# A change to a kernel

A Trainium2 kernel in raw Bass. Each change is traced through the code before it is run; then its result is given, and at the end why.

## The inputs

From the reference program:

~~~python
D_MODEL = 1024
BATCH = 1
SEQ = 512
DEPTH = 2
DEC_BATCH = 1
DEC_SEQ = 512
PAST_LEN = 128
GRID_W = 64
EPS = 1e-6
MLA_HEADS = 8
QK_NOPE = 64
QK_ROPE = 32
V_DIM = 64
Q_LORA = 256
KV_LORA = 256
ROPE_THETA = 10000.0
ATTN_BLOCK = 128
MLA_WIDTH = MLA_HEADS * V_DIM
NA_HEADS = 8
NA_DIM = 64
NA_WIN_H = 8
NA_WIN_W = 16
NA_WIDTH = NA_HEADS * NA_DIM
MIX0_WIDTH = MLA_WIDTH + NA_WIDTH
IN0_SIZES = (Q_LORA, KV_LORA, QK_ROPE, NA_WIDTH, NA_WIDTH, NA_WIDTH, MIX0_WIDTH)
IN0_WIDTH = sum(IN0_SIZES)
ML_HEADS = 4
ML_INNER = 2 * D_MODEL
ML_DIM = ML_INNER // ML_HEADS
ML_CONV = 5
QKV_BLOCK = 4
QKV_NB = ML_INNER // QKV_BLOCK
ML_CHUNK = 128
N_EVEN = (DEPTH + 1) // 2
N_ODD = DEPTH // 2
kernel_name = 'hybrid_mla_natten_mlstm_encoder'
~~~

The reference program's inputs, by name, type and shape:

~~~text
x_prompt: float32 [1, 512, 1024]
x_sample: float32 [1, 512, 1024]
c_prompt: float32 [1, 1024]
c_sample: float32 [1, 1024]
g_norm: float32 [2, 1024]
w_ada: float32 [2, 1024, 3072]
b_ada: float32 [2, 3072]
g_final: float32 [1024]
w_in0: float32 [1, 1024, 3104]
g_qlat: float32 [1, 256]
g_kvlat: float32 [1, 256]
w_uq: float32 [1, 256, 768]
w_ukv: float32 [1, 256, 1024]
na_rpb: float32 [1, 8, 15, 31]
w_out0: float32 [1, 1024, 1024]
w_in1: float32 [1, 1024, 4096]
conv_w: float32 [1, 5, 2048]
conv_b: float32 [1, 2048]
w_q: float32 [1, 512, 4, 4]
w_k: float32 [1, 512, 4, 4]
w_v: float32 [1, 512, 4, 4]
w_gate: float32 [1, 6144, 16]
b_gate: float32 [1, 16]
g_mh: float32 [1, 2048]
skip: float32 [1, 2048]
w_out1: float32 [1, 2048, 1024]
~~~

## The kernel

This version passes the check below. Parts that the changes do not touch are left out, as marked.

~~~python
import concourse.bass as bass
from concourse import mybir
F32 = mybir.dt.float32
F32R = mybir.dt.float32r
ALU = mybir.AluOpType
ACT = mybir.ActivationFunctionType
AX = mybir.AxisListType
P = 128
D = 1024
T = 512
G = 2
DC = D // P
TM = T // P
EPS = 1e-6
LAT = 256
HEADS = 8
# ... lines 17 to 19 left out
GRID_W = 64
ROWS = T // GRID_W
WIN_W = 16
INNER = 2048
IC = INNER // P
ML_H = 4
HC = IC // ML_H
ML_D = INNER // ML_H
TAPS = 5
NEG = -1e30
RPB_R, RPB_C = 15, 31
PADW = 128
BANDS = 14
VA = dict(c=(0, 16), gn=(16, 32), bada=(32, 80), gfin=(80, 88), gq=(88, 90), gkv=(90, 92), convb=(92, 108))
VB = dict(convw=(0, 80), gmh=(80, 96), skip=(96, 112))
CONST = {}
_at = 0
for _n, _w in (("ident", P), ("perm", P), ("ones", P), ("cos", T), ("sin", T), ("dmf", P), ("dmb", P),
               ("sel", 8 * P), ("band", GRID_W), ("blk", 32), ("mf", 1), ("mb", 1), ("eps", 1), ("one", 1), ("mhalf", 1)):
    CONST[_n] = (_at, _at + _w)
    _at += _w
CONST_W = _at
B_LAT, B_NAQK, B_NAV, B_KR = 0, 4, 12, 16
B_GATE, B_OUT0 = 17, 25
B_XM, B_Z, B_OUT1 = 33, 49, 65
B_END = 81
SLOTS = 3
# ... lines 47 to 52 stand in the diff
        if name not in sems:
            sems[name] = nc.alloc_semaphore(name)
        return sems[name]
    free = [0]
    nc.alloc_sbuf_tensor("arena", [P, 53200], F32)
    arena_at = nc.sbuf_base - 4 * 53200
    def take(n, at=None):
        lo = free[0] if at is None else at
        if at is None:
            free[0] += (n + 7) // 8 * 8
        assert lo + n <= 53200, (lo, n)
        return nc.alloc_sbuf_tensor_at(f"at_{lo}_{n}", [P, n], F32, offset=arena_at + 4 * lo)[:, :]
    def chunks(ap, w):
        return ap.rearrange("p (c w) -> p c w", w=w)
    def take_r(name, n, at=None):
        lo = free[0] if at is None else at
# ... lines 69 to 72 left out
    const = take(CONST_W)
    def cst(name, rows=P):
        a, b = CONST[name]
        return const[0:rows, a:b]
    ident = cst("ident")
# ... lines 78 to 81 left out
    rsg = take(TM)
    modg = take(2 * 24).rearrange("p (l c) -> p l c", l=2)
    sclg = take(2 * DC).rearrange("p (l c) -> p l c", l=2)
    bif = take(2)
    Gt = chunks(take(IC * P), P)
# ... lines 87 to 99 stand in the diff
        free[0] = LAYER
    at_layer()
    rowsA, rowsB = take(P), take(P)
    siluc = take(DC * G)
    padt = take(PADW)
    rpbt = take(32)
    Araw = take(3 * 64).rearrange("p (w c i) -> p w c i", w=3, i=4)
    X = take(3 * IC * P).rearrange("p (w c m) -> p w c m", w=3, m=P)
    wg = chunks(take(3 * IC * 16), 16)
# ... lines 109 to 113 left out
    PROLOGUE_END = free[0]
# ... lines 115 to 129 left out
    k_lo = free[0]
# ... lines 131 to 134 left out
    rinv = take(64)
    q_lo = free[0]
    qcat = chunks(take(8 * T), T)
    otok = chunks(take(4 * D), D)
    sg0 = chunks(take(2 * T, at=LAYER), T)
    otmp = chunks(take(2 * T, at=LAYER + 2 * T), T)
    o_lo = q_lo + 8 * T
    xin = chunks(take(4 * D, at=o_lo), D)
    assert PROLOGUE_END <= o_lo
    t0 = chunks(take(3 * T, at=o_lo), T)
    t1 = chunks(take(3 * T, at=o_lo + 3 * T), T)
    lsq = chunks(take(4 * T, at=q_lo), T)
    dg = take(T, at=q_lo)
    navT = chunks(take(2 * T, at=n_lo + 3 * 4 * T + 8 * T), T)
    lnl = chunks(take(2 * T, at=q_lo + 4 * T), T)
    lrs = chunks(take(2 * T, at=q_lo + 6 * T), T)
    qpe = chunks(take(2 * T, at=o_lo + 6 * T), T)
    def pair(name, hi_at, lo_at, n=DC):
        return (chunks(take_r(name + "_hi", n * T, at=hi_at), T), chunks(take_r(name + "_lo", n * T, at=lo_at), T))
    h_A = pair("h_a", k_lo, o_lo)
    h_D = pair("h_d", n_lo, n_lo + DC * T)
    o_D = pair("o_d", n_lo + 2 * DC * T, q_lo)
    assert n_lo + 3 * DC * T <= q_lo
    at_layer()
# ... lines 159 to 190 stand in the diff
        return PS[n][:, :]
    def va(name, n=0):
        return vecA[:, VA[name][0] + n:VA[name][0] + n + 1]
    def vb(name, n=0):
        return vecB[:, VB[name][0] + n:VB[name][0] + n + 1]
    def w_src(b):
        def cut(w, lo, n=P):
            return w[:, lo:lo + n].rearrange("(k p) n -> p k n", p=P)
# ... lines 199 to 218 left out
    def act_split_first(act, b):
        act.wait_ge(sem("w_first"), 16 * SLOTS)
        act.activation(whi[:, b], wring[:, b], ACT.Copy).then_inc(sem("w_hi_first"), 1)
    def dve_split_first(dve, b):
        dve.wait_ge(sem("w_hi_first"), b + 1)
        dve.tensor_tensor(wlo[:, b], wring[:, b], whi[:, b].bitcast(F32), ALU.subtract).then_inc(sem("w_lo_first"), 1)
    def wait_split(pe, b):
        if b < PAIRS:
            pe.wait_ge(sem("w_lo_first"), PAIRS)
        else:
            pe.wait_ge(sem("w_lo"), b + 1 - PAIRS)
    def act_split(act, b):
        if b >= B_END:
            return
        if b < SLOTS:
            act.wait_ge(sem("w_first"), 16 * SLOTS)
        else:
            act.wait_ge(sem(f"w_in{b % SLOTS}"), 16 * (b // SLOTS))
        act.wait_ge(sem("blk_done"), b - PAIRS + 1)
        act.activation(whi[:, b % PAIRS], wring[:, b % SLOTS], ACT.Copy).then_inc(sem("w_hi"), 1)
# ... lines 239 to 243 left out
            .then_inc(sem("w_lo"), 1)
    ADA = 2 * DC
    with nc.Block() as block:
# ... lines 247 to 263 left out
        def _(pool):
# ... lines 265 to 274 left out
            lo = GRID_W - WIN_W
# ... lines 276 to 290 left out
            pool.tensor_tensor(flat, flat, cst("mhalf").to_broadcast([P, TM * G]), ALU.pow).then_inc(sem("p_rsx"), 1)
        @block.vector
        def _(dve):
# ... lines 294 to 299 left out
            def mod_columns(dve, l):
                dve.wait_ge(sem("p_modT"), l + 1)
                lo = VA["bada"][0] + 24 * l
# ... lines 303 to 332 left out
            lo = VA["gn"][0]
# ... lines 334 to 357 left out
        def _(pe):
            def ada(l, between=None):
# ... lines 360 to 362 left out
                for k in range(DC):
                    b = DC * l + k
                    pe.wait_ge(sem(f"p_w{b % 4}"), 16 * (b // 4 + 1))
                    for n in range(6):
                        lo = 32 * (n % 4)
# ... lines 368 to 387 left out
            def ada_T(l):
                pe.wait_ge(sem("p_modrow"), 6 * (l + 1))
                for c in range(3 * DC):
                    at = G * c
# ... lines 392 to 403 left out
    def stream_weights(sp, consumed_to):
        while streamed[0] < min(consumed_to + PAIRS + SLOTS, B_END):
            b = streamed[0]
            if b - SLOTS >= PAIRS:
                sp.wait_ge(sem("w_lo"), b - SLOTS + 1 - PAIRS)
            sp.dma_start(wring[:, b % SLOTS], w_src(b)).then_inc(sem(f"w_in{b % SLOTS}"), 16)
            streamed[0] += 1
    def three(pe, o, stationary, moving, first, final):
        pe.matmul(o, stationary[0], moving[0], start=first, stop=False)
        pe.matmul(o, stationary[0], moving[1], start=False, stop=False)
        return pe.matmul(o, stationary[1], moving[0], start=False, stop=final)
# ... lines 415 to 424 left out
        pe.matmul(ps(bank), cst("ones"), acc, start=True, stop=False)
        pe.wait_ge(sem("sq_done"), DC * n)
        pe.matmul(ps(bank), cst("ones"), sqb[:, (DC - 1) % 2], start=False, stop=True).then_inc(sem("ms_full"), 1)
    def act_rstd(act, n, bank, ln_t):
        act.activation(warm, cst("one"), ACT.Ln).then_inc(sem("warm"), 1)
        act.wait_ge(sem("ms_full"), n)
        act.activation(ln_t, ps(bank), ACT.Ln, bias=cst("eps"), scale=1.0 / D).then_inc(sem("ln_done"), 1)
        act.wait_ge(sem("ln_done"), n)
        act.activation(rstd, ln_t, ACT.Exp, scale=-0.5).then_inc(sem("rstd_done"), 1)
# ... lines 434 to 444 left out
                dve.wait_ge(sem("h_hi"), DC * n + k + 1)
# ... lines 446 to 452 left out
            act.activation(h[0][:, c], htmp[:, c % 2], ACT.Identity, bias=modg[:, l, c:c + 1]).then_inc(sem("h_hi"), 1)
# ... lines 454 to 463 left out
                last.then_inc(sem("blk_done"), 1)
# ... lines 465 to 469 left out
        last.then_inc(sem("blk_done"), 1)
# ... lines 471 to 475 left out
    with nc.Fori(0, G) as g:
        with nc.Block() as block:
            @block.sync
            def _(sp):
                stream_weights(sp, 3)
                for k in range(2):
                    for dst, w, a, e in ((uq[:, k, 0:512], w_uq, 0, NOPE), (uq[:, k, 512:768], w_uq, NOPE, QK),
                                         (ukv[:, k, 0:512], w_ukv, 0, NOPE), (ukv[:, k, 512:1024], w_ukv, NOPE, NOPE + VD)):
                        src = w[k * P:(k + 1) * P, :].rearrange("p (h d) -> p h d", h=HEADS)[:, :, a:e]
# ... lines 485 to 492 left out
                        pe.matmul(ps(4), cst("ones"), dg, start=True, stop=True).then_inc(sem("rs_full"), 1)
# ... lines 494 to 514 left out
                                last = pe.matmul(ps(5 + n), cst("ones"), lsq[:, 2 * n + c], start=(c == 0), stop=(c == 1))
# ... lines 516 to 527 left out
            def evacuate(copy, b):
                src = ps(b % 4)
# ... lines 530 to 573 left out
                    dve.wait_ge(sem("blk_done"), b + 1)
# ... lines 575 to 601 left out
                            act.activation(lnl[:, n], ps(5 + n), ACT.Ln, bias=cst("eps"), scale=1.0 / LAT)\
# ... lines 603 to 606 left out
                    act.wait_ge(sem("blk_done"), b + 1)
# ... lines 608 to 613 left out
        with nc.Block() as block:
# ... lines 615 to 630 left out
            def _(dve):
# ... lines 632 to 639 left out
                for h in range(HEADS):
                    k, lo = h // 4, 32 * (h % 4)
# ... lines 642 to 698 left out
        UN = 2 * HEADS * TM
        with nc.Block() as block:
            SB = (0, 1, 6, 7)
            LT, LV = 2, 4
            @block.sync
            def _(sp):
                for h in range(HEADS):
                    if h >= 2:
                        sp.wait_ge(sem("c_bias"), TM * (h - 1))
                    for rr in range(2):
                        src = bass.AP(tensor=rpb_pad.tensor, offset=h * RPB_R * PADW + (1 - rr) * PADW,
# ... lines 710 to 756 left out
            def _(dve):
                for i in range(UN + LV):
                    if i < UN:
                        u, m = divmod(i, TM)
                        dve.wait_ge(sem("c_s"), i + 1)
                        src = ps(SB[i % 4])
                        if u >= HEADS:
# ... lines 764 to 770 left out
                            bias = T2[:, h % 2].rearrange("p (e k) -> p e k", k=GRID_W)[:, e:e + ROWS, ::-1]
# ... lines 772 to 774 left out
                            src = sb[:, i % 2]
# ... lines 776 to 786 left out
            def _(act):
                for i in range(UN + LT):
                    if i < UN:
# ... lines 790 to 792 left out
                        src = ps(SB[i % 4]) if i < UN // 2 else sb[:, i % 2]
                        act.activation(Pt[:, i % 3], src, ACT.Exp, bias=nmx[:, i:i + 1],
                                       accum_out=rsum[:, i:i + 1]).then_inc(sem("c_exp"), 1)
# ... lines 796 to 815 left out
                        last.then_inc(sem("blk_done"), 1)
# ... lines 817 to 823 left out
                        last = pe.matmul(ps(0)[:, m:m + 1], part[:, m * P:(m + 1) * P], cst("ones")[:, 0:1],
                                         start=(k == 0), stop=(k == 1))
# ... lines 826 to 830 left out
                    dve.wait_ge(sem("blk_done"), b0 + kblocks * (j + 1))
# ... lines 832 to 845 left out
        with nc.Block() as block:
# ... lines 847 to 869 left out
                    act.wait_ge(sem("blk_done"), B_GATE + c + 1)
# ... lines 871 to 876 left out
            def _(dve):
                dve_h(dve, 1, 0, h_D)
                for c in range(DC):
# ... lines 880 to 882 left out
                    dve.tensor_tensor(otmp[:, c % 2], ps(c % 2), sg0[:, c % 2], ALU.mult).then_inc(sem("d_tmp"), 1)
# ... lines 884 to 888 left out
        E_BANK, GATE_BANK = 4, 7
# ... lines 890 to 899 left out
        def act_up(act):
            act_rstd(act, 1, 0, lnv1)
            act_h(act, 2, 1, h_E)
            for c in range(IC + 1):
                if c < IC:
                    act.wait_ge(sem("blk_done"), B_XM + c + 1)
                    act.activation(xm[:, c], ps(E_BANK + c % 3), ACT.Copy).then_inc(sem("e_xm"), 1)
                    act_split(act, B_XM + c + PAIRS)
                if c >= 1:
                    act.wait_ge(sem("e_conv"), TAPS * c)
                    act.activation(xc[:, c - 1], yconv[:, (c - 1) % 2], ACT.Silu, bias=va("convb", c - 1))\
                        .then_inc(sem("e_xc"), 1)
        def dve_up(dve):
            dve.wait_ge(sem("rstd_done"), 2)
            dve_h(dve, 2, 1, h_E)
            for c in range(IC):
                src, y = ps(E_BANK + c % 3), yconv[:, c % 2]
                dve_split(dve, B_XM + c + PAIRS)
                dve.wait_ge(sem("e_xm"), c + 1)
                if c >= 2:
                    dve.wait_ge(sem("e_xc"), c - 1)
                dve.tensor_scalar(y, src, vb("convw", 2 * IC + c), None, ALU.mult).then_inc(sem("e_conv"), 1)
                for n, t in enumerate((0, 1, 3, 4)):
                    d = t - 2
                    lo, hi = max(0, -d), T - max(0, d)
# ... lines 925 to 931 stand in the diff
                last = pe.matmul(ps(GATE_BANK)[0:40], Weff[:, 2 * c + a], src[:, c],
# ... lines 933 to 953 stand in the diff
                n[0] += 1
                ins.then_inc(sem("f_dve"), 1)
                dve.wait_ge(sem("f_dve"), n[0])
            def blend(o, fwd, bwd):
                link(dve.tensor_scalar(o, fwd, cst("mf", 8), None, ALU.mult))
                link(dve.scalar_tensor_tensor(o, bwd, cst("mb", 8), o, ALU.mult, ALU.add))
            dve.memset(gOnes, 1.0)
            dve.wait_ge(sem("f_pre"), 1)
            link(dve.tensor_scalar(gF, ps(GATE_BANK)[32:40], bif[0:8, 1:2], None, ALU.add))
            dve.scalar_tensor_tensor(gE, gF, -1.0, gF, ALU.mult, ALU.max).then_inc(sem("f_abs"), 1)
            dve.tensor_scalar(gI, ps(GATE_BANK)[0:8], bif[0:8, 0:1], None, ALU.add).then_inc(sem("f_gI"), 1)
# ... lines 965 to 1143 stand in the diff
                def link(ins):
# ... lines 1145 to 1211 stand in the diff
            @block.sync
            def _(sp):
                stream_weights(sp, B_END)
                sp.wait_ge(sem("blk_done"), B_OUT1)
                for m in range(TM):
                    sp.dma_start(xin[:, m], xs[G - 1, m * P:(m + 1) * P, :]).then_inc(sem("x_in"), 16)
                sp.wait_ge(sem("w_lo"), B_END - PAIRS)
# ... lines 1219 to 1234 left out
            def _(act):
                act_h(act, 3, 1, h_E)
                for c in range(IC):
                    act.wait_ge(sem("blk_done"), B_Z + c + 1)
                    act.activation(sg1[:, c % 2], ps(1 + c % 3), ACT.Silu).then_inc(sem("h_sg"), 1)
                    act_split(act, B_Z + c + PAIRS)
                    act.wait_ge(sem("h_tmp"), c + 1)
                    act.activation(u_H[0][:, c], utmp[:, c % 2], ACT.Copy).then_inc(sem("h_uhi"), 1)
                h_act(act)
            @block.vector
            def _(dve):
                dve_h(dve, 3, 1, h_E)
                for c in range(IC):
# ... lines 1248 to 1254 stand in the diff
                        .then_inc(sem("h_u"), 1)
                h_dve(dve)
        with nc.Block() as block:
            def bank(n):
                return ps(1 + n % 7)
            @block.scalar
            def _(act):
                act.activation(warm, cst("one"), ACT.Ln).then_inc(sem("warm"), 1)
                act.wait_ge(sem("ms_full"), 2)
                act.activation(lnv1[:, 0:TM], ps(0)[:, 0:TM], ACT.Ln, bias=cst("eps"), scale=1.0 / D)\
                    .then_inc(sem("i_ln"), 1)
                act.wait_ge(sem("i_ln"), 1)
                act.activation(yrs, lnv1[:, 0:TM], ACT.Exp, scale=-0.5).then_inc(sem("i_rs"), 1)
# ... lines 1268 to 1305 left out
def constants():
# ... lines 1307 to 1326 left out
    sel = np.zeros((8, 8, P))
# ... lines 1328 to 1331 left out
    lo = np.clip(col - WIN_W // 2, 0, GRID_W - WIN_W)
# ... lines 1333 to 1369 left out
~~~

## The check

Each version is built for the chip and then run in the instruction-level simulator with its race detector on. The run must end, and the outputs must be finite and agree with the reference within bounds. A version can fail by a data race, a semaphore race, a deadlock, NaN or inf, wrong values, a read of memory that it has not written, or a refusal by the build. The simulator fills memory that was never written with NaN and refuses most reads of bytes that still belong to an earlier tile.

## Change 1, to the kernel above

~~~diff
--- before.py
+++ after.py
@@ -47,6 +47,7 @@
 PAIRS = 2
 def trunk(nc, xs, vec_srcs, w_ada, w_in0, w_uq, w_ukv, rpb, w_out0, w_in1, w_q, w_k, w_v, w_gate, b_gate,
           w_out1, const_in, out):
+    a_rows = nc.dram_tensor("a_rows", (2 * ML_H, T), F32, kind="Internal").ap()
     rpb_pad = nc.dram_tensor("rpb_pad", (HEADS * RPB_R, PADW), F32, kind="Internal").ap()
     sems = {}
     def sem(name):
@@ -87,13 +88,16 @@
     BDv = chunks(take(IC * P), P)
     Weff = chunks(take(2 * IC * 40), 40)
     xT = chunks(take(DC * T), T)
+    htmp_lo = free[0]
     htmp = chunks(take(2 * T), T)
     rstd = take(T)
     yrs = take(TM)
     warm = take(1)
     whi = take_r("w_hi", PAIRS * DC * P).rearrange("p (s k n) -> p s k n", s=PAIRS, k=DC)
     wlo = take_r("w_lo", PAIRS * DC * P).rearrange("p (s k n) -> p s k n", s=PAIRS, k=DC)
+    ring_lo = free[0]
     wring = take(SLOTS * DC * P).rearrange("p (s k n) -> p s k n", s=SLOTS, k=DC)
+    acc_lo = free[0]
     acc = take(T)
     LAYER = free[0]
     def at_layer():
@@ -159,32 +163,32 @@
     xm = chunks(take(IC * T), T)
     xc = chunks(take(IC * T), T)
     L1 = free[0]
+    h_E = pair("h_e", L1, L1 + DC * T)
+    free[0] = L1 + 2 * DC * T
+    yconv = chunks(take(2 * T), T)
     sq1 = chunks(take(2 * T), T)
     lnv1 = take(T)
     utmp = chunks(take(2 * T), T)
-    yconv = chunks(take(2 * T), T)
     sg1 = chunks(take(2 * T), T)
-    h_E = pair("h_e", free[0], free[0] + DC * T)
     u_H = pair("u_h", LAYER, LAYER + IC * T, n=IC)
-    assert free[0] + 2 * DC * T <= 53200
-    free[0] = L1
-    Vt = chunks(take(4 * T), T)
-    kk = chunks(take(4 * T), T)
-    Pd = take(2 * 1280)
-    Dm = chunks(take(4 * T), T)
-    Mm = chunks(take(2 * T), T)
-    nf = take(T)
-    hs = chunks(take(4 * T), T)
-    denr = take(T)
-    mrow = take(T)
+    Vs = pair("v_g", L1, L1 + 4 * T, n=4)
+    kks = pair("kk_g", L1 + 8 * T, L1 + 12 * T, n=4)
+    pts = pair("pt_g", L1 + 8 * T, L1 + 12 * T, n=4)
+    Pn = chunks(take(4 * T, at=L1 + 16 * T), T)
+    gA = take(T, at=L1 + 20 * T)[0:8, :]
+    xcs = pair("xc_g", L1 + 21 * T, L1 + 25 * T, n=4)
+    assert L1 + 29 * T <= 53200
+    Dm = chunks(take(4 * T, at=ring_lo), T)
+    Am = chunks(take(2 * T, at=ring_lo + 4 * T), T)
+    Abc = chunks(take(2 * T, at=htmp_lo), T)
+    g_rows = [take(T, at=L1 + (16 + n) * T) for n in range(4)] + [take(T, at=ring_lo + n * T) for n in range(2)]
+    free[0] = acc_lo
     cols = take(64).rearrange("p (m k r) -> p m k r", m=4, k=2)
-    den = take(8)
+    den = chunks(take(8), 2)
     bnst = take(4 * 6)
     mv = take(8).rearrange("p (m k) -> p m k", k=2)
-    hrs = take(4)
-    hln = take(4)
-    free[0] = L1
-    g_rows = [take(T, at=L1 + T * (8 + n)) for n in range(14)]
+    hrs = take(8)
+    hln = take(8)
     yst = chunks(take(4 * D, at=LAYER), D)
     PS = [nc.alloc_psum_tensor(f"ps{n}", [P, T], F32) for n in range(8)]
     def ps(n):
@@ -925,7 +929,7 @@
                     dve.wait_ge(sem("e_conv"), TAPS * c + n + 1)
                     dve.scalar_tensor_tensor(y[:, lo:hi], src[:, lo + d:hi + d], vb("convw", t * IC + c),
                                              y[:, lo:hi], ALU.mult, ALU.add).then_inc(sem("e_conv"), 1)
-        (gI, gF, gE, gL, gLF, gOnes, gBf, gBr, gB, gA, gMf, gMr, gBM, gFl) = [r[0:8, :] for r in g_rows]
+        gI, gF, gE, gB, gR, gOnes = [r[0:8, :] for r in g_rows]
         def pe_gates(pe, c):
             pe.wait_ge(sem("e_xc"), c + 1)
             for a, src in ((0, xc), (1, xm)):
@@ -933,21 +937,14 @@
                                  start=(c == 0 and a == 0), stop=(c == IC - 1 and a == 1))
             if c == IC - 1:
                 last.then_inc(sem("f_pre"), 1)
-        def pe_gate_columns(pe):
-            pe.wait_ge(sem("f_fl"), 1)
-            for m in range(TM):
-                pe.transpose(ps(3)[:, 16 * m:16 * m + 8], gA[:, m * P:(m + 1) * P], ident[0:8, 0:8])
-                last = pe.transpose(ps(3)[:, 16 * m + 8:16 * m + 16], gFl[:, m * P:(m + 1) * P], ident[0:8, 0:8])
-            last.then_inc(sem("f_cols"), 1)
-            pe.wait_ge(sem("f_colc"), 1)
         def act_gates(act):
             act.wait_ge(sem("f_abs"), 1)
             act.activation(gE, gE, ACT.Exp, scale=-1.0).then_inc(sem("f_act"), 1)
             act.wait_ge(sem("f_act"), 1)
-            act.activation(gL, gE, ACT.Ln, bias=cst("one", 8)).then_inc(sem("f_act"), 1)
+            act.activation(gE, gE, ACT.Ln, bias=cst("one", 8)).then_inc(sem("f_act"), 1)
         def act_floor(act):
             act.wait_ge(sem("f_bm"), 1)
-            act.activation(gFl, gBM, ACT.Exp, scale=-1.0).then_inc(sem("f_fl"), 1)
+            act.activation(gE, gE, ACT.Exp, scale=-1.0).then_inc(sem("f_fl"), 1)
         def dve_gates(dve, meanwhile):
             n = [0]
             def link(ins):
@@ -965,179 +962,231 @@
             meanwhile()
             dve.wait_ge(sem("f_gI"), 1)
             dve.wait_ge(sem("f_act"), 2)
-            link(dve.scalar_tensor_tensor(gLF, gF, 0.0, gL, ALU.min, ALU.subtract))
-            dve.tensor_tensor_scan(gBf, gOnes, gLF, 0.0, ALU.mult, ALU.add)
-            link(dve.tensor_tensor_scan(gBr[:, ::-1], gOnes, gLF[:, ::-1], 0.0, ALU.mult, ALU.add))
-            blend(gB, gBf, gBr)
+            link(dve.scalar_tensor_tensor(gF, gF, 0.0, gE, ALU.min, ALU.subtract))
+            dve.tensor_tensor_scan(gB, gOnes, gF, 0.0, ALU.mult, ALU.add)
+            link(dve.tensor_tensor_scan(gR[:, ::-1], gOnes, gF[:, ::-1], 0.0, ALU.mult, ALU.add))
+            blend(gB, gB, gR)
             link(dve.tensor_tensor(gA, gI, gB, ALU.subtract))
-            dve.tensor_tensor_scan(gMf, gOnes, gA, 0.0, ALU.mult, ALU.max)
-            link(dve.tensor_tensor_scan(gMr[:, ::-1], gOnes, gA[:, ::-1], 0.0, ALU.mult, ALU.max))
-            blend(mrow[0:8, :], gMf, gMr)
-            dve.tensor_tensor(gBM, gB, mrow[0:8, :], ALU.add).then_inc(sem("f_bm"), 1)
+            dve.sem_inc(sem("f_a"), 1)
+            dve.tensor_tensor_scan(gI, gOnes, gA, 0.0, ALU.mult, ALU.max)
+            link(dve.tensor_tensor_scan(gR[:, ::-1], gOnes, gA[:, ::-1], 0.0, ALU.mult, ALU.max))
+            blend(gI, gI, gR)
+            dve.tensor_tensor(gE, gB, gI, ALU.add).then_inc(sem("f_bm"), 1)
             dve.wait_ge(sem("f_cols"), 1)
-            dve.tensor_copy(cols.rearrange("p m k r -> p (m k r)"), ps(3)[:, 0:64]).then_inc(sem("f_colc"), 1)
-        OFF = ((0, 512, 896, 1152), (0, 128, 384, 768))
-        def span(d, j):
-            return (j * P, T) if d == 0 else (0, (j + 1) * P)
-        def Pw(d, j):
-            lo, hi = span(d, j)
-            return Pd[:, 1280 * d + OFF[d][j]:1280 * d + OFF[d][j] + hi - lo]
+            src = ps(4)[:, 0:64].rearrange("p (m k r) -> p m k r", m=4, k=2)
+            dve.tensor_scalar(cols[:, :, 0], src[:, :, 0], -1.0, None, ALU.mult).then_inc(sem("f_colc"), 1)
+            dve.tensor_copy(cols[:, :, 1], src[:, :, 1]).then_inc(sem("f_colc"), 1)
+        def reach(d, i):
+            return (0, (i + 1) * P) if d == 0 else (i * P, T)
         with nc.Block() as block:
             @block.sync
             def _(sp):
-                stream_weights(sp, B_Z)
+                stream_weights(sp, B_Z - SLOTS)
+                sp.wait_ge(sem("f_a"), 1)
+                sp.dma_start(a_rows, gA).then_inc(sem("g_ar"), 16)
+                sp.wait_ge(sem("g_ar"), 16)
+                for h in range(ML_H):
+                    if h == 0:
+                        sp.wait_ge(sem("e_xc"), IC)
+                    else:
+                        sp.wait_ge(sem("g_D"), 14 * h)
+                        sp.wait_ge(sem("g_Am"), 2 * h)
+                    for d in range(2):
+                        r = 4 * d + h
+                        sp.dma_start(Abc[:, d], a_rows[r:r + 1, :].to_broadcast([P, T])).then_inc(sem("g_ab"), 16)
             @block.gpsimd
             def _(pool):
+                def split_x(h, c):
+                    n = h * HC + c
+                    pool.wait_ge(sem("e_xc"), n + 1)
+                    if h == 0 and c == 0:
+                        pool.wait_ge(sem("h_hi"), 3 * DC)
+                    if h > 0:
+                        pool.wait_ge(sem("g_s"), 4 * h)
+                    pool.tensor_copy(xcs[0][:, c], xc[:, n]).then_inc(sem("g_xh"), 1)
+                    pool.wait_ge(sem("g_xh"), n + 1)
+                    pool.tensor_tensor(xcs[1][:, c], xc[:, n], xcs[0][:, c].bitcast(F32), ALU.subtract)\
+                        .then_inc(sem("g_xs"), 1)
+                def masked(h):
+                    pool.wait_ge(sem("g_ab"), 32 * (h + 1))
+                    if h > 0:
+                        pool.wait_ge(sem("g_D"), 14 * h)
+                    else:
+                        pool.wait_ge(sem("w_lo"), B_Z)
+                    for d in range(2):
+                        mask = cst("dmf" if d else "dmb").unsqueeze(1).to_broadcast([P, TM, P])
+                        pool.tensor_tensor(chunks(Am[:, d], P), chunks(Abc[:, d], P), mask, ALU.subtract)\
+                            .then_inc(sem("g_Am"), 1)
+                def norm_factors(h, m):
+                    n = 4 * h + m
+                    pool.wait_ge(sem("g_mv"), n + 1)
+                    pool.tensor_scalar(hln[:, m:m + 1], mv[:, m, 1:2], cst("eps"), None, ALU.add).then_inc(sem("g_ln"), 1)
+                    pool.wait_ge(sem("g_ln"), n + 1)
+                    pool.tensor_tensor(hrs[:, m:m + 1], hln[:, m:m + 1], cst("mhalf"), ALU.pow).then_inc(sem("g_rp"), 1)
+                    pool.wait_ge(sem("g_rp"), n + 1)
+                    pool.tensor_scalar(hrs[:, 4 + m:5 + m], mv[:, m, 0:1], hrs[:, m:m + 1], -1.0, ALU.mult, ALU.mult)\
+                        .then_inc(sem("g_rs"), 1)
+                for c in range(HC):
+                    split_x(0, c)
+                masked(0)
+                for c in range(HC):
+                    split_x(1, c)
+                masked(1)
                 for h in range(ML_H):
-                    pool.wait_ge(sem("g_s"), 4 * h + 4)
+                    for c in range(HC):
+                        if h + 2 < ML_H:
+                            split_x(h + 2, c)
+                        norm_factors(h, c)
                     for c in range(HC):
                         n = h * HC + c
+                        pool.wait_ge(sem("g_kf"), n + 1)
                         pool.tensor_scalar(xc[:, n], xc[:, n], vb("skip", n), None, ALU.mult)\
                             .then_inc(sem("g_skx"), 1)
-                    pool.wait_ge(sem("g_mv"), 4 * h + 4)
-                    pool.tensor_scalar(hln, mv[:, :, 1], cst("eps"), None, ALU.add).then_inc(sem("g_ln"), 1)
-                    pool.wait_ge(sem("g_ln"), h + 1)
-                    pool.tensor_tensor(hrs, hln, cst("mhalf").to_broadcast([P, TM]), ALU.pow).then_inc(sem("g_rs"), 1)
+                    if h + 2 < ML_H:
+                        masked(h + 2)
             @block.tensor
             def _(pe):
-                def prep(h):
-                    for n in range(8):
-                        if h == 0 and n == 4:
-                            pe_gates(pe, IC - 2)
-                            pe_gates(pe, IC - 1)
-                        if h == 0 and n >= 2:
-                            if n - 2 < 4:
-                                pe.wait_ge(sem("g_v"), n - 1)
-                            else:
-                                pe.wait_ge(sem("g_kk"), n - 5)
-                        if h > 0:
-                            if n < 2:
-                                if h >= 2:
-                                    pe.wait_ge(sem("g_u"), HC * (h - 2) + 3 + n)
-                                else:
-                                    pe.wait_ge(sem("g_kk"), 3 + n)
-                            elif n < 6:
-                                pe.wait_ge(sem("g_v"), 4 * h + n - 1)
-                            else:
-                                pe.wait_ge(sem("g_kk"), 4 * h + n - 5)
-                        o = ps(n % 2)
-                        if n < 4:
-                            for c in range(HC):
-                                last = pe.matmul(o[:, c * P:(c + 1) * P], xm[:, h * HC + c, n * P:(n + 1) * P],
-                                                 BDv[:, h * HC + c], start=True, stop=True)
-                            last.then_inc(sem("g_vf"), 1)
+                def keys(h):
+                    for c in range(HC):
+                        n = h * HC + c
+                        if h == 1:
+                            pe.wait_ge(sem("f_gI"), 1)
+                        elif h > 1:
+                            pe.wait_ge(sem("g_hn"), 4 * (h - 2) + c + 1)
+                        pe.wait_ge(sem("e_xc"), n + 1)
+                        pe.matmul(ps(c + (4 if h else 0)), Gt[:, n], xc[:, n], start=True, stop=True)\
+                            .then_inc(sem("g_kf"), 1)
+                def token_values(h):
+                    for n in range(TM):
+                        if h == 0:
+                            pe.wait_ge(sem("g_kk"), n + 1)
+                        elif h + 1 < ML_H:
+                            pe.wait_ge(sem("g_kk"), 4 * (h + 1) + n + 1)
                         else:
-                            c = h * HC + n - 4
-                            pe.matmul(o, Gt[:, c], xc[:, c], start=True, stop=True).then_inc(sem("g_kf"), 1)
-                def maxima(h):
-                    for d in range(2):
-                        if h > 0:
-                            pe.wait_ge(sem("g_D"), 14 * h)
-                            pe.wait_ge(sem("g_den"), h)
-                        r = 4 * d + h
-                        lo = CONST["sel"][0] + r * P
-                        last = pe.matmul(ps(2 + d), const[0:8, lo:lo + P], mrow[0:8, :], start=True, stop=True)
-                    last.then_inc(sem("g_mf"), 1)
+                            pe.wait_ge(sem("g_hn"), 4 * (h - 1) + n + 1)
+                        o = ps(n + (4 if h else 0))
+                        for c in range(HC):
+                            last = pe.matmul(o[:, c * P:(c + 1) * P], xm[:, h * HC + c, n * P:(n + 1) * P],
+                                             BDv[:, h * HC + c], start=True, stop=True)
+                        last.then_inc(sem("g_vf"), 1)
                 def scores(h):
-                    for j in range(TM):
-                        if j == 0:
-                            pe.wait_ge(sem("g_kk"), 4 * h + 4)
-                        if h == 0 and j == TM - 1:
-                            pe.wait_ge(sem("f_gI"), 1)
-                        if h > 0:
-                            pe.wait_ge(sem("g_hs"), 4 * (h - 1) + (3 if j < 2 else 4))
+                    pe.wait_ge(sem("g_kk"), 4 * h + 4)
+                    pe.wait_ge(sem("g_xs"), 4 * h + 4)
+                    for i in range(TM):
+                        if h == 0:
+                            pe.wait_ge(sem("g_v"), i + 1)
+                        else:
+                            pe.wait_ge(sem("g_P"), 8 * (h - 1) + 2 * (i + 1))
                         for c in range(HC):
-                            last = pe.matmul(ps(4 + j), kk[:, c, j * P:(j + 1) * P], xc[:, h * HC + c],
-                                             start=(c == 0), stop=(c == HC - 1))
+                            last = three(pe, ps(i), (xcs[0][:, c, i * P:(i + 1) * P], xcs[1][:, c, i * P:(i + 1) * P]),
+                                         (kks[0][:, c], kks[1][:, c]), c == 0, c == HC - 1)
                         last.then_inc(sem("g_s"), 1)
+                def gate_columns():
+                    pe.wait_ge(sem("f_fl"), 1)
+                    pe.wait_ge(sem("g_kk"), 4 + 1)
+                    for m in range(TM):
+                        pe.transpose(ps(4)[:, 16 * m:16 * m + 8], gI[:, m * P:(m + 1) * P], ident[0:8, 0:8])
+                        last = pe.transpose(ps(4)[:, 16 * m + 8:16 * m + 16], gE[:, m * P:(m + 1) * P], ident[0:8, 0:8])
+                    last.then_inc(sem("f_cols"), 1)
+                def turn(h):
+                    pe.wait_ge(sem("g_Pn"), 4 * h + 4)
+                    for s in range(TM):
+                        if h == 0:
+                            pe.wait_ge(sem("g_kk"), 4 + s + 1)
+                            pe.wait_ge(sem("f_colc"), 2)
+                        else:
+                            pe.wait_ge(sem("g_u"), 4 * (h - 1) + s + 1)
+                        for i in range(TM):
+                            last = pe.transpose(ps(4 + s)[:, i * P:(i + 1) * P], Pn[:, i, s * P:(s + 1) * P], ident)
+                        last.then_inc(sem("g_t"), 1)
                 def values(h):
-                    pe.wait_ge(sem("g_P"), 8 * h + 8)
                     pe.wait_ge(sem("g_v"), 4 * h + 4)
-                    def weighted(d, m, o, rhs):
-                        js = range(0, m + 1) if d == 0 else range(m, TM)
-                        for j in js:
-                            lo = m * P - span(d, j)[0]
-                            last = pe.matmul(o, Pw(d, j)[:, lo:lo + P], rhs(j), start=(j == js[0]), stop=(j == js[-1]))
-                        return last
-                    for n in range(TM):
-                        for d in range(2):
-                            j = n if d == 0 else TM - 1 - n
-                            lo, hi = span(d, j)
-                            last = pe.matmul(ps(2 + d)[32 * d:32 * d + 1, lo:hi], cst("ones")[:, 0:1], Pw(d, j),
-                                             start=(n == 0), stop=(n == TM - 1))
-                    last.then_inc(sem("g_denr"), 1)
+                    pe.wait_ge(sem("g_pt"), 4 * h + 4)
                     for m in range(TM):
-                        if m >= 2:
-                            pe.wait_ge(sem("g_hs"), 4 * h + m - 1)
-                        for d in range(2):
-                            last = weighted(d, m, ps(4 + 2 * (m % 2) + d), lambda j: Vt[:, j])
+                        for s in range(TM):
+                            last = three(pe, ps(4 + m), (pts[0][:, s, m * P:(m + 1) * P], pts[1][:, s, m * P:(m + 1) * P]),
+                                         (Vs[0][:, s], Vs[1][:, s]), s == 0, s == TM - 1)
                         last.then_inc(sem("g_num"), 1)
-                        if m == 0:
-                            pe.wait_ge(sem("g_denc"), 2 * h + 2)
-                            for d in range(2):
-                                for k in range(TM):
-                                    last = pe.transpose(ps(2 + d)[:, k:k + 1], denr[32 * d:32 * d + 1, k * P:(k + 1) * P],
-                                                        cst("ones")[32 * d:32 * d + 1, 0:1])
-                            last.then_inc(sem("g_denf"), 1)
                 def back(h):
                     pe.wait_ge(sem("g_hn"), 4 * h + 4)
                     for c in range(HC):
-                        n = h * HC + c
-                        if c < 2:
-                            pe.wait_ge(sem("g_kk"), 4 * min(h + 2, ML_H) - 1 + c)
-                        else:
-                            pe.wait_ge(sem("g_u"), n - 1)
+                        if h + 1 < ML_H:
+                            pe.wait_ge(sem("g_v"), 4 * (h + 1) + c + 1)
                         for m in range(TM):
-                            last = pe.transpose(ps(c % 2)[:, m * P:(m + 1) * P], hs[:, m, c * P:(c + 1) * P], ident)
+                            last = pe.transpose(ps(4 + c)[:, m * P:(m + 1) * P],
+                                                xm[:, h * HC + m, c * P:(c + 1) * P], ident)
                         last.then_inc(sem("g_tr"), 1)
                 pe_up(pe)
-                prep(0)
+                keys(0)
+                token_values(0)
+                pe_gates(pe, IC - 2)
+                pe_gates(pe, IC - 1)
+                scores(0)
+                keys(1)
+                gate_columns()
                 for h in range(ML_H):
-                    scores(h)
-                    if h == 0:
-                        pe_gate_columns(pe)
-                        maxima(0)
+                    if h + 1 < ML_H:
+                        scores(h + 1)
+                    turn(h)
                     values(h)
+                    if h + 2 < ML_H:
+                        keys(h + 2)
                     if h + 1 < ML_H:
-                        prep(h + 1)
-                        maxima(h + 1)
+                        token_values(h + 1)
                     back(h)
             @block.scalar
             def _(act):
-                def copy_v(h):
-                    for m in range(4):
-                        act.wait_ge(sem("g_vf"), 4 * h + m + 1)
-                        if h > 0 and m == 0:
-                            act.wait_ge(sem("g_num"), 4 * h)
-                        act.activation(Vt[:, m], ps(m % 2), ACT.Copy).then_inc(sem("g_v"), 1)
+                def hi_keys(h):
+                    for c in range(HC):
+                        act.wait_ge(sem("g_kf"), 4 * h + c + 1)
+                        if h == 0 and c == 0:
+                            act.wait_ge(sem("blk_done"), B_Z)
+                        if h == 1 and c == 0:
+                            act.wait_ge(sem("g_s"), 4)
+                        act.activation(kks[0][:, c], ps(c + (4 if h else 0)), ACT.Copy).then_inc(sem("g_kh"), 1)
+                def hi_values(h):
+                    for n in range(TM):
+                        act.wait_ge(sem("g_vf"), 4 * h + n + 1)
+                        act.activation(Vs[0][:, n], ps(n + (4 if h else 0)), ACT.Copy).then_inc(sem("g_vh"), 1)
+                def decay(h, i):
+                    if i == 0:
+                        act.wait_ge(sem("g_Am"), 2 * h + 2)
+                    if h == 0 and i == 0:
+                        act.wait_ge(sem("f_colc"), 2)
+                    if 4 * h + i >= 2:
+                        act.wait_ge(sem("g_Pn"), 4 * h + i - 1)
+                    for d in range(2):
+                        a = cols[:, i, 0, 4 * d + h:4 * d + h + 1]
+                        sl = Dm[:, 2 * (i % 2) + d]
+                        act.activation(sl[:, i * P:(i + 1) * P], Am[:, d, i * P:(i + 1) * P], ACT.Exp, bias=a)\
+                            .then_inc(sem("g_D"), 1)
+                        lo, hi = (0, i * P) if d == 0 else ((i + 1) * P, T)
+                        if hi > lo:
+                            act.activation(sl[:, lo:hi], Abc[:, d, lo:hi], ACT.Exp, bias=a).then_inc(sem("g_D"), 1)
+                def normalise(h, m):
+                    act.wait_ge(sem("g_rs"), 4 * h + m + 1)
+                    act.activation(xm[:, h * HC + m], ps(4 + m), ACT.Identity, bias=hrs[:, 4 + m:5 + m],
+                                   scale=hrs[:, m:m + 1]).then_inc(sem("g_hn"), 1)
                 act_up(act)
-                copy_v(0)
+                hi_keys(0)
                 act_gates(act)
+                hi_values(0)
                 act_floor(act)
+                hi_keys(1)
+                for i in range(TM):
+                    decay(0, i)
                 for h in range(ML_H):
-                    act.wait_ge(sem("g_mf"), h + 1)
-                    act.wait_ge(sem("g_Mm"), 2 * h + 2)
-                    for j in range(TM):
-                        if j >= 2 or h > 0:
-                            act.wait_ge(sem("g_P"), 8 * h + 2 * (j - 1))
-                        for d in range(2):
-                            lo, hi = span(d, j)
-                            a = cols[:, j, 0, 4 * d + h:4 * d + h + 1]
-                            sl = Dm[:, 2 * (j % 2) + d]
-                            act.activation(sl[:, j * P:(j + 1) * P], Mm[:, d, j * P:(j + 1) * P], ACT.Exp, bias=a,
-                                           scale=-1.0).then_inc(sem("g_D"), 1)
-                            lo, hi = (lo + P, hi) if d == 0 else (lo, hi - P)
-                            if hi > lo:
-                                act.activation(sl[:, lo:hi], ps(2 + d)[:, lo:hi], ACT.Exp, bias=a, scale=-1.0)\
-                                    .then_inc(sem("g_D"), 1)
-                    act.wait_ge(sem("g_den"), h + 1)
-                    for m in range(TM):
-                        act.wait_ge(sem("g_num"), 4 * h + m + 1)
-                        if m or h:
-                            act.wait_ge(sem("g_hs"), 4 * h + m)
-                        act.activation(nf, ps(4 + 2 * (m % 2)), ACT.Copy, scale=den[:, m:m + 1]).then_inc(sem("g_nf"), 1)
+                    for s in range(TM):
+                        act.wait_ge(sem("g_t"), 4 * h + s + 1)
+                        act.activation(pts[0][:, s], ps(4 + s), ACT.Copy).then_inc(sem("g_ph"), 1)
+                    for i in range(TM):
+                        if h + 1 < ML_H:
+                            decay(h + 1, i)
+                        normalise(h, i)
+                    if h + 2 < ML_H:
+                        hi_keys(h + 2)
                     if h + 1 < ML_H:
-                        copy_v(h + 1)
+                        hi_values(h + 1)
             @block.vector
             def _(dve):
                 dves = [0]
@@ -1145,67 +1194,73 @@
                     dves[0] += 1
                     ins.then_inc(sem("g_dve"), 1)
                     dve.wait_ge(sem("g_dve"), dves[0])
-                def copy_k(h):
-                    if h == 0:
-                        dve.wait_ge(sem("e_xc"), IC)
+                def lo_keys(h):
                     for c in range(HC):
-                        dve.wait_ge(sem("g_kf"), 4 * h + c + 1)
-                        dve.tensor_copy(kk[:, c], ps(c % 2)).then_inc(sem("g_kk"), 1)
-                def maxima(h):
-                    dve.wait_ge(sem("g_mf"), h + 1)
+                        dve.wait_ge(sem("g_kh"), 4 * h + c + 1)
+                        dve.tensor_tensor(kks[1][:, c], ps(c + (4 if h else 0)), kks[0][:, c].bitcast(F32), ALU.subtract)\
+                            .then_inc(sem("g_kk"), 1)
+                def lo_values(h):
+                    for n in range(TM):
+                        dve.wait_ge(sem("g_vh"), 4 * h + n + 1)
+                        dve.tensor_tensor(Vs[1][:, n], ps(n + (4 if h else 0)), Vs[0][:, n].bitcast(F32), ALU.subtract)\
+                            .then_inc(sem("g_v"), 1)
+                def weights(h, i):
+                    n = 4 * h + i
+                    dve.wait_ge(sem("g_s"), n + 1)
+                    dve.wait_ge(sem("g_D"), 14 * h + (3, 7, 11, 14)[i])
+                    sl = [Dm[:, 2 * (i % 2) + d] for d in range(2)]
                     for d in range(2):
-                        mask = cst("dmb" if d else "dmf").unsqueeze(1).to_broadcast([P, TM, P])
-                        dve.tensor_tensor(chunks(Mm[:, d], P), chunks(ps(2 + d), P), mask, ALU.add)\
-                            .then_inc(sem("g_Mm"), 1)
+                        lo, hi = reach(d, i)
+                        dve.scalar_tensor_tensor(sl[d][:, lo:hi], ps(i)[:, lo:hi], ML_D ** -0.5, sl[d][:, lo:hi],
+                                                 ALU.mult, ALU.mult, accum_out=den[:, i, d:d + 1]).then_inc(sem("g_P"), 1)
+                    dve.wait_ge(sem("g_P"), 2 * n + 2)
+                    floor = cols[:, i, 1].rearrange("p (d r) -> p d r", d=2)[:, :, h]
+                    r = den[:, i]
+                    t = hln[:, 4:6]
+                    link(dve.scalar_tensor_tensor(t, r, -1.0, floor, ALU.mult, ALU.max))
+                    link(dve.tensor_tensor(r, r, t, ALU.max))
+                    link(dve.reciprocal(r, r))
+                    if h > 0 and i == 0:
+                        dve.wait_ge(sem("g_t"), 4 * h)
+                    lo, hi = i * P, (i + 1) * P
+                    ins = dve.tensor_scalar(Pn[:, i, 0:hi], sl[0][:, 0:hi], r[:, 0:1], None, ALU.mult)
+                    if hi < T:
+                        dve.tensor_scalar(Pn[:, i, hi:T], sl[1][:, hi:T], r[:, 1:2], None, ALU.mult)
+                    link(ins)
+                    dve.scalar_tensor_tensor(Pn[:, i, lo:hi], sl[1][:, lo:hi], r[:, 1:2], Pn[:, i, lo:hi],
+                                             ALU.mult, ALU.add).then_inc(sem("g_Pn"), 1)
+                def stats(h, m):
+                    dve.wait_ge(sem("g_num"), 4 * h + m + 1)
+                    link(dve.bn_stats(bnst[:, 6 * m:6 * m + 6], ps(4 + m)))
+                    if h > 0:
+                        dve.wait_ge(sem("g_rs"), 4 * (h - 1) + m + 1)
+                    dve.bn_aggr(mv[:, m], bnst[:, 6 * m:6 * m + 6]).then_inc(sem("g_mv"), 1)
+                def meanwhile():
+                    lo_values(0)
                 dve_up(dve)
-                dve_gates(dve, lambda: copy_k(0))
-                maxima(0)
+                lo_keys(0)
+                dve_gates(dve, meanwhile)
+                lo_keys(1)
+                for i in range(TM):
+                    weights(0, i)
                 for h in range(ML_H):
-                    nD = 14 * h
-                    for j in range(TM):
-                        dve.wait_ge(sem("g_s"), 4 * h + j + 1)
-                        nD += 3 if j in (0, TM - 1) else 4
-                        dve.wait_ge(sem("g_D"), nD)
-                        for d in range(2):
-                            lo, hi = span(d, j)
-                            dve.scalar_tensor_tensor(Pw(d, j), ps(4 + j)[:, lo:hi], ML_D ** -0.5,
-                                                     Dm[:, 2 * (j % 2) + d, lo:hi], ALU.mult, ALU.mult)\
-                                .then_inc(sem("g_P"), 1)
-                    dve.wait_ge(sem("g_denr"), h + 1)
-                    for d in range(2):
-                        dve.tensor_copy(denr[32 * d:32 * d + 1, :], ps(2 + d)[32 * d:32 * d + 1]).then_inc(sem("g_denc"), 1)
-                    dve.wait_ge(sem("g_denf"), h + 1)
-                    if h:
-                        dve.wait_ge(sem("g_nf"), 4 * h)
-                    for d in range(2):
-                        dd = den[:, TM * d:TM * d + TM]
-                        link(dve.scalar_tensor_tensor(dd, ps(2 + d)[:, 0:TM], -1.0, cols[:, :, 1, 4 * d + h],
-                                                      ALU.mult, ALU.max))
-                        link(dve.tensor_tensor(dd, ps(2 + d)[:, 0:TM], dd, ALU.max))
-                    dve.reciprocal(den, den).then_inc(sem("g_den"), 1)
-                    dve.wait_ge(sem("g_den"), h + 1)
-                    for m in range(TM):
-                        dve.wait_ge(sem("g_nf"), 4 * h + m + 1)
-                        if h > 0 and m == 0:
-                            dve.wait_ge(sem("g_tr"), 4 * h)
-                        dve.scalar_tensor_tensor(hs[:, m], ps(4 + 2 * (m % 2) + 1), den[:, 4 + m:5 + m], nf,
-                                                 ALU.mult, ALU.add).then_inc(sem("g_hs"), 1)
-                        dve.wait_ge(sem("g_hs"), 4 * h + m + 1)
-                        link(dve.bn_stats(bnst[:, 6 * m:6 * m + 6], hs[:, m]))
-                        dve.bn_aggr(mv[:, m], bnst[:, 6 * m:6 * m + 6]).then_inc(sem("g_mv"), 1)
-                    dve.wait_ge(sem("g_mv"), 4 * h + 4)
-                    dve.wait_ge(sem("g_rs"), h + 1)
-                    for m in range(TM):
-                        dve.tensor_scalar(hs[:, m], hs[:, m], mv[:, m, 0:1], hrs[:, m:m + 1], ALU.subtract, ALU.mult)\
-                            .then_inc(sem("g_hn"), 1)
+                    for s in range(TM):
+                        dve.wait_ge(sem("g_ph"), 4 * h + s + 1)
+                        dve.tensor_tensor(pts[1][:, s], ps(4 + s), pts[0][:, s].bitcast(F32), ALU.subtract)\
+                            .then_inc(sem("g_pt"), 1)
+                    for i in range(TM):
+                        if h + 1 < ML_H:
+                            weights(h + 1, i)
+                        stats(h, i)
+                    if h + 2 < ML_H:
+                        lo_keys(h + 2)
                     if h + 1 < ML_H:
-                        copy_k(h + 1)
-                        maxima(h + 1)
+                        lo_values(h + 1)
                     for c in range(HC):
                         n = h * HC + c
                         dve.wait_ge(sem("g_tr"), n + 1)
                         dve.wait_ge(sem("g_skx"), n + 1)
-                        dve.scalar_tensor_tensor(xm[:, n], ps(c % 2), vb("gmh", n), xc[:, n], ALU.mult, ALU.add)\
+                        dve.scalar_tensor_tensor(xc[:, n], ps(4 + c), vb("gmh", n), xc[:, n], ALU.mult, ALU.add)\
                             .then_inc(sem("g_u"), 1)
         with nc.Block() as block:
             h_pe, h_dve, h_act = residual(2, B_OUT1, 2, u_H, 1, sq1, "h_u")
@@ -1248,7 +1303,7 @@
                     dve.wait_ge(sem("h_sg"), c + 1)
                     if c >= 2:
                         dve.wait_ge(sem("h_u"), c - 1)
-                    dve.tensor_tensor(utmp[:, c % 2], xm[:, c], sg1[:, c % 2], ALU.mult).then_inc(sem("h_tmp"), 1)
+                    dve.tensor_tensor(utmp[:, c % 2], xc[:, c], sg1[:, c % 2], ALU.mult).then_inc(sem("h_tmp"), 1)
                     dve_split(dve, B_Z + c + PAIRS)
                     dve.wait_ge(sem("h_uhi"), c + 1)
                     dve.tensor_tensor(u_H[1][:, c], utmp[:, c % 2], u_H[0][:, c].bitcast(F32), ALU.subtract)\
~~~

### Trace

1. Hunks in order.
 - `a_rows`: an internal DRAM tensor of 8 by 512.
 - `htmp_lo`, `ring_lo`, `acc_lo`: new names for existing offsets.
 - SBUF map: `h_E` at L1..16T, `yconv` at 16T, `sq1` at 18T, `lnv1` at 20T, `Vs`/`kks`/`pts` over `h_E`, `Pn` at 16T..20T, `gA` at 20T, `xcs` at 21T..29T. `Dm`, `Am`, `gR`, `gOnes` lie on the weight ring, `Abc` on `htmp`, `cols` and the small columns on `acc`.
 - Gates: six rows plus `gA`, new increment `f_a`, `pe_gate_columns` removed, column copy now from bank 4 with `f_colc` counting to 2.
 - Sync: streams to `B_Z - SLOTS`, then the `a_rows` round trip and `g_ab`.
 - Pool, PE, Act and DVE: new head loops on banks 0-3 (head 0 keys, all scores) and 4-7 (the rest).
 - Last hunk: `utmp` reads `xc` instead of `xm`.

2. Space. The new bound is `assert L1 + 29 * T <= 53200`. L1 is LAYER + 32T, so LAYER must be at most 53200 - 31232 = 21968 words. The printed takes before LAYER sum to 21576 words: const 2792, small columns 80, Gt and BDv 4096, Weff 1280, xT 4096, htmp 1024, rstd 512, yrs and warm 16, whi and wlo 4096, ring 3072, acc 512. That leaves 392 words (1568 bytes) for the takes in the left-out lines. vecA and vecB need about 224 of them by the VA and VB tables. The total cannot be completed because those lines are hidden, so no refusal can be forecast here.

3. Ring overlay: can a live weight block be under `Dm` or `Am`? `stream_weights(sp, 46)` stops at min(46+5, 81) = 51, so blocks 0..50 are loaded. `act_split(act, B_XM + c + PAIRS)` at c=15 is block 50, and after it `w_lo` is 49. `masked(0)` waits `w_lo >= B_Z` = 49, so slot 2 (block 50) is free before `Am` is written. `gR` and `gOnes` occupy slot 0, whose last block is 48; its split is earlier on the DVE itself, covered by DVE's later `e_conv` waits before it writes them, and after the Act copy was waited for through `w_hi`. `Dm` later covers `gR` and `gOnes`, but `decay(0, 0)` waits `f_colc >= 2`, after the last scan. The overlay holds.

4. `h_E` overlay. `kks` covers its low half and `Vs` its high half. `hi_keys(0)` waits `blk_done >= 49`, which covers blocks 0..48, so PE has finished reading `h_E`. The DVE writes come after `g_kh` or `g_vh`, hence after that wait too.

5. Do the gate rows at 16T..20T hit a live `yconv`? The first write of `gF` follows `f_pre`. That follows `pe_gates(15)`, which waits `e_xc >= 16`, so every Silu read of `yconv` has ended.

6. Row round trip. `link(...gA...)` waits for completion of `gA`, and only then does `dve.sem_inc(sem("f_a"), 1)` issue. The store is waited through `g_ar >= 16` before the broadcasts. `g_ab` is waited at 32(h+1), the full count of both DMAs, which agrees with the Trainium skill on DMA: only the full count means that the data landed. For h >= 1 sync waits `g_D >= 14h` and `g_Am >= 2h`. `decay` makes 3, 4, 4, 3 = 14 increments per head, matching `(3, 7, 11, 14)`.

7. Start-up on each queue, with values.
 - PE: `keys(0)` writes banks 0-3, `g_kf` = 4. `token_values(0)` needs `g_kk` 1..4.
 - Act: `hi_keys(0)` gives `g_kh` = 4, then `act_gates` waits `f_abs`.
 - DVE: `lo_keys(0)` gives `g_kk` = 4, then enters `dve_gates`.
 - PE then does `token_values(0)` (`g_vf` = 4) and `pe_gates(14)`, `pe_gates(15)`, giving `f_pre` = 1.
 - DVE passes `f_pre` and raises `f_abs` and `f_gI`. `meanwhile()` is `lo_values(0)` and needs `g_vh` 1..4, which Act gives after `act_gates`. Then `g_v` = 4.
 No cycle so far.

8. Continuing. PE `scores(0)` needs `g_kk >= 4`, `g_xs >= 4`, `g_v >= i+1`; all arrive, and `g_s` = 4. `keys(1)` needs `f_gI >= 1` and `e_xc`; it writes banks 4-7 and `g_kf` = 8. DVE does the scans and raises `f_bm`; Act `act_floor` raises `f_fl` = 1.

9. PE enters `gate_columns()`: `pe.wait_ge(sem("f_fl"), 1)` passes, then `pe.wait_ge(sem("g_kk"), 4 + 1)`. Who raises `g_kk` to 5? The only increment is in `lo_keys`, and four came from `lo_keys(0)`. The fifth is the first trip of `lo_keys(1)`.

10. Where does DVE stand then? Its program is `lo_keys(0)`, `dve_gates(dve, meanwhile)`, `lo_keys(1)`. Near the end of `dve_gates` stands `dve.wait_ge(sem("f_cols"), 1)`. `f_cols` is raised only by the last transpose in `gate_columns`, behind the PE wait of step 9. So DVE waits for `f_cols` before it can issue `lo_keys(1)`, and PE waits for `lo_keys(1)` before it can raise `f_cols`.

11. Could `meanwhile` break the cycle? Its body is `lo_values(0)` alone, which raises `g_v` and never `g_kk`. Could Act help? `hi_keys(1)` runs after `act_floor` and raises `g_kh` to 8, but it does not touch `g_kk`. The removed `pe_gate_columns` waited only on `f_fl` and wrote bank 3. The new wait exists because bank 4 holds head 1's first keys until DVE has subtracted from them. No other printed line raises either semaphore, so the cycle is closed on every schedule.

12. Remaining places, briefly. In `turn(0)`, `g_kk >= 4 + s + 1` and `f_colc >= 2` are both behind the same block. In the last hunk `utmp` reads `xc[:, c]` before `u_H[1][:, c]` overwrites those bytes later on the same engine, with `h_uhi` waited between; that order is right.

13. Weighing. The build limit cannot be totalled but shows no overflow. The overlays up to the stall are ordered by waits. The first certain failure is the mutual wait: PE at `g_kk >= 5`, DVE at `f_cols >= 1`, with Act, Pool and sync then starving behind them in the first trip of the group loop. The forecast is a deadlock.

Verdict before the run: it deadlocks (chance of passing: 2 in 100).

### Result

The version deadlocked.

~~~text
DeadlockException: Deadlock detected!
simulate(): machine quiescent with 39 timeline(s) still parked — deadlock:
  core 0 I-4416: parked on SemWait { wait: SyncWait { sync_type: semaphore, id: 191, ant_name: Some("g_D"), wait_mode: sem_ge_imm, wait_value: Some(14), wait_reg: None }, receive_overhead_ns: 0 }
  core 0 I-4471: parked on SemWait { wait: SyncWait { sync_type: semaphore, id: 190, ant_name: Some("g_ab"), wait_mode: sem_ge_imm, wait_value: Some(64), wait_reg: None }, receive_overhead_ns: 8 }
  core 0 I-5217: parked on SemWait { wait: SyncWait { sync_type: semaphore, id: 203, ant_name: Some("g_kk"), wait_mode: sem_ge_imm, wait_value: Some(5), wait_reg: None }, receive_overhead_ns: 29 }
  core 0 I-6008: parked on SemWait { wait: SyncWait { sync_type: semaphore, id: 212, ant_name: Some("f_colc"), wait_mode: sem_ge_imm, wait_value: Some(2), wait_reg: None }, receive_overhead_ns: 8 }
[cut]
~~~

## Trying a fix

Steps 9 to 11 found it: I-5217 is parked on `g_kk` 5, the PE wait in `gate_columns`, with `f_colc` 2, `g_D` 14 and `g_ab` 64 starving behind it. A repair must run `lo_keys(1)` before DVE waits for `f_cols`, after `f_bm`, which Act needs first.

~~~diff
--- before.py
+++ after.py
@@ -946,5 +946,5 @@
             act.wait_ge(sem("f_bm"), 1)
             act.activation(gE, gE, ACT.Exp, scale=-1.0).then_inc(sem("f_fl"), 1)
-        def dve_gates(dve, meanwhile):
+        def dve_gates(dve, meanwhile, before_columns):
             n = [0]
             def link(ins):
@@ -973,4 +973,5 @@
             blend(gI, gI, gR)
             dve.tensor_tensor(gE, gB, gI, ALU.add).then_inc(sem("f_bm"), 1)
+            before_columns()
             dve.wait_ge(sem("f_cols"), 1)
             src = ps(4)[:, 0:64].rearrange("p (m k r) -> p m k r", m=4, k=2)
@@ -1240,6 +1241,5 @@
                 dve_up(dve)
                 lo_keys(0)
-                dve_gates(dve, meanwhile)
-                lo_keys(1)
+                dve_gates(dve, meanwhile, lambda: lo_keys(1))
                 for i in range(TM):
                     weights(0, i)
~~~

After `f_bm`, Act passes `act_floor` and runs `hi_keys(1)`, whose `g_kf` and `g_s` come from PE work ahead of `gate_columns`. DVE then raises `g_kk` to 8, PE transposes, and `f_cols` follows. No count or address changes, and bank 4 is still read before it is overwritten. The later head loops, never yet run, seem ordered by their waits; a hidden race or wrong value there is the remaining risk. Chance of passing: 80 in 100.

The patched version failed with a data race.

~~~text
RaceCondition: Single-core race (core 0)
WRITE(at_46224_4096_105) without proper synchronization with prior op READ(at_47568_1024_125) which is Pool instruction #149, but this WRITE is only synchronized with Pool instructions through #148. The current op is SDMA packets on HWDGE queue of SP (qSPDynamicHW) engines 0,1,2,3,4,5,6,7,8,9,10,11,12,13,14,15 (#147 on engine 0).
Prior Instruction I-7095 :  PL TensorTensor wait:S[sq_added]>=10 out=[dt.float32@at_21456_512_70_set:[[512, 128], [1, 512]]] in=[dt.float32@at_21456_512_70_set:[[512, 128], [1, 512]], dt.float32@at_47568_1024_125_set+512:[[1024, 128], [1, 512]]] op=AluOpType.add  update:S[sq_added]++1
[cut]
~~~

### A second try, on top of the first

The first fault is gone and one that it hid now shows. The `xin` load, a write of 4096 words from 46224 (`o_lo`), meets Pool's read of the second half of the 1024 words at 47568. With `acc` at 21456, `LAYER` is 21968 and L1 38352, so 47568 is L1 + 18T: `sq1`, moved there by the change. The load waits only for `blk_done` at `B_OUT1`, before `residual` squares into `sq1`. `lnv1`, `utmp` and `sg1` moved under `xin` too. Before, they lay from L1 to L1 + 9T, and only `h_E`, finished by that wait, lay under `xin`. A repair must restore those places from the `u_H` block on; earlier, `xcs` needs `h_E` low. A later load in that block would still bring in data that `lnv1` then clobbers. The message is cut there.

~~~diff
--- before.py
+++ after.py
@@ -172,4 +172,6 @@
     sg1 = chunks(take(2 * T), T)
     u_H = pair("u_h", LAYER, LAYER + IC * T, n=IC)
+    late = (chunks(take(2 * T, at=L1), T), take(T, at=L1 + 2 * T), chunks(take(2 * T, at=L1 + 3 * T), T),
+            chunks(take(2 * T, at=L1 + 7 * T), T), pair("h_z", L1 + 9 * T, L1 + 17 * T))
     Vs = pair("v_g", L1, L1 + 4 * T, n=4)
     kks = pair("kk_g", L1 + 8 * T, L1 + 12 * T, n=4)
@@ -1264,4 +1266,5 @@
                             .then_inc(sem("g_u"), 1)
         with nc.Block() as block:
+            sq1, lnv1, utmp, sg1, h_E = late
             h_pe, h_dve, h_act = residual(2, B_OUT1, 2, u_H, 1, sq1, "h_u")
             @block.sync
~~~

The last two blocks regain the addresses that passed before the change, so of their tiles `xin` overlaps only `h_E`, whose reads `blk_done` counts. The pair ends at L1 + 25T, 51152, inside 53200, and `act_h` and `dve_h` rewrite it in that block. The names are rebound after the head block is built, so left-out lines likely follow. Risks are a left-out line that captured an old name, or a wrong value further on. Chance of passing: 84 in 100.

The patched version passed the check.

The run confirms the patch (simulator only, not a chip). It cures both faults; the tiles of the last two blocks go back to their old places, and the rest of the change stays. "must run" is false: `gate_columns()` without its `g_kk` wait, placed before `keys(1)`, which would then wait for `f_colc`, serves too. "must restore" is false as well: any places clear of `xin` and of the tiles then live would serve. "waits only for `blk_done`" is false: `stream_weights` waits for `w_lo` 76 first, inside `residual`, past `utmp` and `sg1`. "only `h_E`" omits tiles of the old head block, `hs` and `Mm` among them, whose use ended with that block. That left-out lines follow the rebinding was a guess.

## Why change 1 failed

Rule, from the code: an engine runs its own stream in order, so nothing behind an unmet wait can meet it. The kernel before the change transposed into `ps(3)` with only `f_fl` ahead of the transposes, so PE needed nothing from behind the DVE wait for `f_cols`.

The second fault has its own rule: a tile moved in SBUF has to be checked against every tile whose use overlaps its own in time, prefetches of a later block's data included. Splits of blocks past the z loop release the `xin` load, while `residual` still uses `sq1`. In the block after it, `lnv1` is written over loaded `xin` data, which no wait in the loading block can prevent. The old addresses kept both tiles clear of `xin`.

A chip would hang at the first fault too (not run): the Trainium skill on debugging hangs lists an unsatisfiable set of semaphore waits as a cause.

The trace in hindsight. The forecast was right, by the real cause. Steps 9 and 10 decided it. Step 11 is false in "The removed `pe_gate_columns` waited only on `f_fl`": it also ended with `pe.wait_ge(sem("f_colc"), 1)`. Step 1 is false in "4-7 (the rest)": head 0's `token_values` also use banks 0-3. Step 4's "low half" and "high half" hold only for the `lo` and `hi` tiles of `h_E`; by address `Vs` covers the lower half and `kks` the upper. None of these touches the cycle. The space sum of 21576 words, the ring counts 51 and 49, and 14 `g_D` per head recount correctly. Step 3's `w_hi` wait in `dve_split` rests on left-out lines.

The simulator ran the program, so step 2's doubt about the build is settled. The second message puts `acc` at 21456, hence `LAYER` at 21968 words: exactly the limit that step 2 computed. The trace checked overlays up to the stall but did not compare `xin` with the moved `sq1` and `lnv1`. The first try ran past the stall and met that race.

To carry over. When a change adds a wait, for a reused bank or for anything else, follow it to the instruction that releases it: no wait ahead of that instruction on its engine may depend, directly or through other engines, on work behind the new wait. When a change moves SBUF tiles, check each against every tile on the same bytes, data prefetched for a later block included: either their uses are ordered and neither overwrites data still needed, or they need separate places.
